# A change to a kernel

A Trainium2 kernel in Tile. Each change is traced through the code before it is run; then its result is given, and at the end why.

## The inputs

From the reference program:

~~~python
D_MODEL = 1024
BATCH = 1
SEQ = 256
DEPTH = 2
CHUNK = 64
Q_BLOCK = 128
EPS = 1e-6
NEG = -1e30
FOX_HEADS = 4
FOX_DIM = 64
DIFF_HEADS = 4
DIFF_QK = 64
DIFF_V = 2 * DIFF_QK
MLA_HEADS = 4
MLA_NOPE = 64
MLA_ROPE = 32
MLA_V = 64
MLA_Q_RANK = 256
MLA_KV_RANK = 128
ROPE_THETA = 10000.0
D_FF = 2816
CONV_W = 3
MIX_WIDTH = FOX_HEADS * FOX_DIM + DIFF_HEADS * DIFF_V + MLA_HEADS * MLA_V
IN_SIZES = (FOX_HEADS * FOX_DIM, FOX_HEADS * FOX_DIM, FOX_HEADS * FOX_DIM, FOX_HEADS,
            DIFF_HEADS * 2 * DIFF_QK, DIFF_HEADS * 2 * DIFF_QK, DIFF_HEADS * DIFF_V,
            MLA_Q_RANK, MLA_KV_RANK, MLA_ROPE)
IN_COLS = sum(IN_SIZES)
RET_HEAD_DIM = 128
RET_WIDTH = D_MODEL // 2
RET_HEADS = RET_WIDTH // RET_HEAD_DIM
HGRN_HEAD_DIM = 128
HGRN_WIDTH = D_MODEL - RET_WIDTH
HGRN_HEADS = HGRN_WIDTH // HGRN_HEAD_DIM
MIX_WIDTH_2 = RET_WIDTH + HGRN_WIDTH
IN_WIDTHS = [RET_WIDTH] * 4 + [HGRN_WIDTH] * 5
IN_COLS_2 = sum(IN_WIDTHS)
RET_CHUNK = 128
HGRN_CHUNK = 64
def setup_inputs(seed=0):
    out = dict(first_inputs(seed))
    for name, value in second_inputs(seed + 1).items():
        if name != "x":
            out[name + "_2"] = value
    return out
def setup_inputs(seed=0):
    import zlib
    import numpy as np
    out = dict(_drawn_inputs(seed))
    spreads = {}
    factors = {'q_norm_g': 8.0,
     'kv_norm_g': 6.026,
     'ret_norm_g_2': 3.542,
     'hgrn_norm_g_2': 3.692,
     'lower_bounds_2': 5.873,
     'norm2_g_2': 2.732,
     'final_norm_g_2': 2.824}
    for name, (base, spread) in spreads.items():
        noise = np.random.default_rng([zlib.crc32(name.encode()), seed]).standard_normal(out[name].shape)
        drawn = base * np.exp(spread * noise) if base else spread * noise
        out[name] = __import__('jax').numpy.asarray(drawn.astype(out[name].dtype))
    for name, factor in factors.items():
        out[name] = (out[name] * factor).astype(out[name].dtype)
    return out
~~~

## The kernel

This version passes the check below. Parts that the changes do not touch are left out, as marked.

~~~python
import math
from contextlib import ExitStack
import numpy as np
import concourse.bass as bass
import concourse.tile as tile
from concourse import mybir
from concourse._compat import with_exitstack
F32 = mybir.dt.float32
F32R = mybir.dt.float32r
U8 = mybir.dt.uint8
AF = mybir.ActivationFunctionType
OP = mybir.AluOpType
AX = mybir.AxisListType
PSUM = bass.MemoryType.PSUM
T = 256
D = 1024
KD = D // 128
DFF = 2816
NEG = -1e30
EPS = 1e-6
BIG = 3.0e38
R_LN1, R_LN2, R_DIFF, R_QN, R_KVN = 0, 16, 32, 34, 38
R_N1, R_N2, R_RET, R_HGRN, R_LB = 40, 56, 72, 80, 88
N_ROWS = 96
# ... lines 25 to 58 left out
def halves(n=2):
    return [(slice(i * 128, i * 128 + 128)) for i in range(n)]
def interleave(dense, chain):
    active, step, ready = [], 0, None
    chain = list(chain)
    if dense:
        ready = dense[0][0]()
    while step < len(dense) or active or chain:
        active = [g() for n, g in chain if n == step] + active
        chain = [(n, g) for n, g in chain if n > step]
        active = [g for g in active if next(g, StopIteration) is not StopIteration]
        if step < len(dense):
            now = ready
            if step + 1 < len(dense):
                ready = dense[step + 1][0]()
            dense[step][1](now)
        step += 1
class Net:
    def __init__(self, ctx, tc, a):
        self.ctx, self.tc, self.nc, self.a = ctx, tc, tc.nc, a
        self.C = self.pool(ctx, "consts")
        self.S = self.pool(ctx, "small", 8)
        self.pa = self.pool(ctx, "pacc", 4, space=PSUM)
        self.pm = self.pool(ctx, "pmm", 4, space=PSUM)
        self.n = 0
    def pool(self, ctx, name, bufs=1, **kw):
        return ctx.enter_context(self.tc.tile_pool(name=name, bufs=bufs, reuse_waits="tile", **kw))
    def nm(self, s):
        self.n += 1
        return f"{s}_{self.n}"
    def til(self, P, shape, tag, bufs=1, dt=F32):
        return P.tile(shape, dt, tag=tag, name=self.nm(tag), bufs=bufs)
    def acc(self):
        return self.pa.tile([128, 512], F32, tag="acc", name=self.nm("acc"))
    def mm(self):
        return self.pm.tile([128, 512], F32, tag="mm", name=self.nm("mm"))
    def small(self, n, tag="sm"):
        return self.S.tile([128, n], F32, tag=f"{tag}{n}", name=self.nm("sm"))
    def col(self, r):
        return self.pc[:, r:r + 1]
    def ring(self, ctx, name, size, **kw):
        self.RAW, self.ring_size, self.ring_next = self.pool(ctx, name, **kw), size, 0
    def raw(self, src, kc, n):
        t = self.RAW.tile([128, kc, n], F32, tag=f"raw{self.ring_next % self.ring_size}", name=self.nm("raw"))
        self.ring_next += 1
        self.nc.sync.dma_start(t, src)
        return t
    def split_w(self, src, kc, n):
        nc = self.nc
        raw = self.raw(src, kc, n)
        u = kc // 2
        parts = []
        for i in range(2):
            h = self.W.tile([128, u, n], F32R, tag="w", name=self.nm("wh"))
            l = self.W.tile([128, u, n], F32R, tag="w", name=self.nm("wl"))
            r = raw[:, i * u:i * u + u]
            nc.scalar.copy(h, r)
            nc.vector.tensor_sub(l, r, h.bitcast(F32))
            parts.append((h, l))
        return lambda k: (parts[k // u][0][:, k % u], parts[k // u][1][:, k % u])
    def split_x(self, h, l, src, scale=None):
        nc = self.nc
        if scale is None:
            nc.scalar.copy(h, src)
            nc.vector.tensor_sub(l, src, h.bitcast(F32))
        else:
            nc.scalar.activation(h, src, AF.Copy, scale=scale)
            nc.vector.scalar_tensor_tensor(l, src, scale, h.bitcast(F32), OP.mult, OP.subtract)
    def mm_T(self, out, w, ft, x, kc=8):
        nc = self.nc
        for k in range(kc):
            wh, wl = w(k)
            xh, xl = x(k)
            a, b = wh[:, ft * 128:ft * 128 + 128], wl[:, ft * 128:ft * 128 + 128]
            nc.tensor.matmul(out, lhsT=a, rhs=xh, start=k == 0, stop=False)
            nc.tensor.matmul(out, lhsT=a, rhs=xl, start=False, stop=False)
            nc.tensor.matmul(out, lhsT=b, rhs=xh, start=False, stop=k == kc - 1)
    def mm_tok(self, out, x, m, w, c0, n, start, stop):
        nc = self.nc
        (wh, wl), (xh, xl) = w, x
        a, b = xh[:, m * 128:m * 128 + 128], xl[:, m * 128:m * 128 + 128]
        nc.tensor.matmul(out, lhsT=a, rhs=wh[:, c0:c0 + n], start=start, stop=False)
        nc.tensor.matmul(out, lhsT=a, rhs=wl[:, c0:c0 + n], start=False, stop=False)
        nc.tensor.matmul(out, lhsT=b, rhs=wh[:, c0:c0 + n], start=False, stop=stop)
    def item_T(self, w_in, c0, X, done):
        def run(w):
            ps = self.acc()
            for ft in range(2):
                self.mm_T(ps[:, ft * T:ft * T + T], w, ft, X)
            done(ps)
        return [(lambda: self.split_w(w_in[:, c0:c0 + 256].rearrange("(k p) c -> p k c", p=128), 8, 256), run)]
    def items_tok(self, w_in, c0, n, X, done):
        acc = []
        def item(kk):
            def run(w):
                if kk == 0:
                    acc.extend(self.acc() for m in range(2))
                for k in range(4):
                    for m in range(2):
                        self.mm_tok(acc[m][:, :n], X(kk * 4 + k), m, w(k), 0, n, kk + k == 0, kk * 4 + k == 7)
                if kk == 1:
                    done(acc)
            return (lambda: self.split_w(w_in[kk * 512:kk * 512 + 512, c0:c0 + n]
                                         .rearrange("(k p) c -> p k c", p=128), 4, n), run)
        return [item(0), item(1)]
    def proj_T(self, w_in, c0, X):
        out = []
        interleave(self.item_T(w_in, c0, X, out.append), [])
        return out[0]
    def proj_tok(self, w_in, c0, n, X):
        out = []
        interleave(self.items_tok(w_in, c0, n, X, out.append), [])
        return out[0]
    def rpow(self, ms, k):
        r = self.small(k)
        self.nc.gpsimd.tensor_tensor(r, ms, self.mhalf[:, :k], OP.pow)
        return r
    def token_rstd(self, m, junk):
        nc = self.nc
        ss = self.small(2, "ss")
        for n in range(2):
            c = slice(n * 512, n * 512 + 512)
            nc.scalar.activation(junk[:, c], self.x[:, m, c], AF.Square, scale=D ** -0.5, accum_out=ss[:, n:n + 1])
        ms = self.small(1)
        nc.vector.scalar_tensor_tensor(ms, ss[:, 0:1], EPS, ss[:, 1:2], OP.add, OP.add)
        return self.rpow(ms, 1)
    def token_norm(self, P):
        nc = self.nc
        xs = self.til(P, [128, 2, D], "xs")
        for m in range(2):
            r = self.token_rstd(m, xs[:, m])
            for n in range(2):
                c = slice(n * 512, n * 512 + 512)
                nc.vector.tensor_scalar(xs[:, m, c], self.x[:, m, c], r, None, OP.mult)
        return xs
    def transposed(self, xs):
        for kk in range(KD // 2):
            ps = self.mm()
            for m in range(2):
                for j in range(2):
                    k = kk * 2 + j
                    self.nc.tensor.transpose(ps[:, j * T + m * 128:j * T + m * 128 + 128],
                                             xs[:, m, k * 128:k * 128 + 128], self.ident)
            for j in range(2):
                yield kk * 2 + j, ps[:, j * T:j * T + T]
    def norm_T(self, P, row):
        xs = self.token_norm(P)
        xh = self.til(P, [128, KD, T], "xh", dt=F32R)
        xl = self.til(P, [128, KD, T], "xl", dt=F32R)
        for k, ps in self.transposed(xs):
            self.split_x(xh[:, k], xl[:, k], ps, self.col(row + k))
        return lambda k: (xh[:, k], xl[:, k])
    def setup(self):
        nc, a, C = self.nc, self.a, self.C
        self.x = C.tile([128, 2, D], F32, name="x_res")
        for m in range(2):
            nc.sync.dma_start(self.x[:, m], a["x"][0, m * 128:m * 128 + 128, :])
        self.ident = C.tile([128, 128], F32, name="ident")
        nc.sync.dma_start(self.ident, a["ident"])
        self.mhalf = C.tile([128, 8], F32, name="mhalf")
        nc.vector.memset(self.mhalf, -0.5)
        self.pc = C.tile([128, N_ROWS], F32, name="pcols")
        with ExitStack() as st:
            R = self.pool(st, "rows")
            rows = R.tile([N_ROWS, 128], F32, name="rows")
            for j, (nme, r) in enumerate((("ln1_g", R_LN1), ("ln2_g", R_LN2), ("diff_norm_g", R_DIFF),
                                          ("q_norm_g", R_QN), ("kv_norm_g", R_KVN), ("norm1_g_2", R_N1),
                                          ("norm2_g_2", R_N2), ("ret_norm_g_2", R_RET), ("hgrn_norm_g_2", R_HGRN),
                                          ("lower_bounds_2", R_LB))):
                s = a[nme].rearrange("l (k p) -> (l k) p", p=128)
                (nc.scalar if j % 2 else nc.sync).dma_start(rows[r:r + s.shape[0]], s)
            ps = self.mm()
            nc.tensor.transpose(ps[:, :N_ROWS], rows, self.ident[:N_ROWS, :N_ROWS])
            nc.vector.tensor_copy(self.pc, ps[:, :N_ROWS])
    def const(self, P, name, shape, dt=F32):
        t = P.tile(shape, dt, name=f"c_{name}")
        self.nc.sync.dma_start(t, self.a[name])
        return t
    def setup_a(self, P):
# ... lines 238 to 244 left out
        lam = P.tile([128, 2, 4, 64], F32, name="lam_in")
        for j, nme in enumerate(("lam_q1", "lam_k1", "lam_q2", "lam_k2")):
            s = a[nme]
            q.dma_start(lam[:, :, j, :], bass.AP(tensor=s.tensor, offset=s.offset, ap=[[0, 128], [64, 2], [1, 64]]))
        fb = a["fgate_b"]
        self.fb = P.tile([128, 2, 4], F32, name="fgate_b")
        q.dma_start(self.fb, bass.AP(tensor=fb.tensor, offset=fb.offset, ap=[[0, 128], [4, 2], [1, 4]]))
        pr = P.tile([128, 2, 2, 64], F32, name="lam_pr")
        lv = lam.rearrange("p l (a b) d -> p l a b d", b=2)
        nc.vector.tensor_tensor(pr, lv[:, :, :, 0, :], lv[:, :, :, 1, :], OP.mult)
        sm = P.tile([128, 4], F32, name="lam_s")
        nc.vector.tensor_reduce(sm, pr.rearrange("p l a d -> p (l a) d"), AX.X, OP.add)
        ex = P.tile([128, 4], F32, name="lam_e")
        nc.scalar.activation(ex, sm, AF.Exp)
        exv = ex.rearrange("p (l a) -> p l a", a=2)
        self.lam = P.tile([128, 2], F32, name="lam")
        nc.vector.tensor_sub(self.lam, exv[:, :, 0], exv[:, :, 1])
        self.dg = P.tile([128, 2], F32, name="diff_g")
# ... lines 263 to 266 left out
    def setup_conv(self, P, A):
        nc, a = self.nc, self.a
        self.cv = P.tile([128, 2, 4, 44], F32, name="conv_cols")
        ps = self.mm()
        for l in range(2):
            crow = self.X.tile([44, 4, 128], F32, tag="xs", name=self.nm("crow"))
            nc.gpsimd.dma_start(crow[:, 0:3, :], a["conv_w"][l].rearrange("w (t p) -> t w p", p=128))
            nc.gpsimd.dma_start(crow[:, 3, :], a["conv_b"][l].rearrange("(t p) -> t p", p=128))
            for j in range(4):
                c = (l * 4 + j) * 44
                nc.tensor.transpose(ps[:, c:c + 44], crow[:, j, :], self.ident[:44, :44])
        nc.vector.tensor_copy(self.cv.rearrange("p a b c -> p (a b c)"), ps[:, :352])
    def softmax(self, A, ps, bias, tag):
        nc = self.nc
        ns = self.til(A, [128, 384], "ns", 3)
        mx = self.small(2, "mx")
        p = self.til(A, [128, 384], "p" + tag, 4 if tag == "0" else 3)
        rs = self.small(2, "rs")
        for m, (c, n) in enumerate(((0, 128), (128, 256))):
            nc.vector.tensor_tensor_reduce(ns[:, c:c + n], ps[:, c:c + n], bias[:, c:c + n], -1.0, BIG,
                                           OP.add, OP.min, accum_out=mx[:, m:m + 1])
            nc.scalar.activation(p[:, c:c + n], ns[:, c:c + n], AF.Exp, bias=mx[:, m:m + 1], scale=-1.0,
                                 accum_out=rs[:, m:m + 1])
        return p, rs
    def transpose_p(self, A, p):
        nc = self.nc
        ps = self.mm()
        for b in range(3):
            nc.tensor.transpose(ps[:, b * 128:b * 128 + 128], p[:, b * 128:b * 128 + 128], self.ident)
        pt = self.til(A, [128, 384], "pt", 3)
        nc.scalar.copy(pt, ps[:, :384])
        return pt
    def mixer_a(self, i, A, CA):
        nc, a = self.nc, self.a
        w_in = a["w_in"][i]
        X = self.norm_T(self.X, R_LN1 + i * 8)
        tile_ = lambda shape, tag, bufs=1, dt=F32: self.til(A, shape, tag, bufs, dt)
        QT = ((0, 128), (128, 256))
        o_pairs = {}
        def pair(k0):
            if k0 not in o_pairs:
                o_pairs[k0] = (self.til(self.X, [128, 2, T], "oh", 3, F32R), self.til(self.X, [128, 2, T], "ol", 3, F32R))
            return o_pairs[k0]
        wq = tile_([128, 2, 384], "wq")
        nc.sync.dma_start(wq, a["w_uq"][i].rearrange("(k p) c -> p k c", p=128))
# ... lines 312 to 316 left out
        kT = A.tile([96, 4, T], F32, tag="kT", name=self.nm("kT"))
        qT = A.tile([96, 4, T], F32, tag="qT", name=self.nm("qT"))
# ... lines 319 to 335 left out
        def latent():
# ... lines 337 to 349 left out
            for m in range(2):
# ... lines 351 to 356 left out
                self.rope_a_apply(A, qs[:, m, :, 64:96], pv[:, :, 64:96], 1, m, 4)
            for hh in range(2):
                ps = self.mm()
                for j in range(2):
                    nc.tensor.matmul(ps[0:64, j * T:j * T + T], lhsT=wkv[:, 2 * hh + j, 0, :], rhs=ckvT, start=True,
                                     stop=True)
                nc.scalar.copy(kT[0:64, 2 * hh:2 * hh + 2].rearrange("p a b -> p (a b)"), ps[0:64])
            yield
            for hh in range(2):
                ps = self.mm()
                for j in range(2):
                    for m in range(2):
                        c = (j * 2 + m) * 128
                        nc.tensor.transpose(ps[0:96, c:c + 128], qs[:, m, 2 * hh + j], self.ident)
                nc.vector.tensor_copy(qT[:, 2 * hh:2 * hh + 2].rearrange("p a b -> p (a b)"), ps[0:96])
            ps = self.mm()
            for m in range(2):
                nc.tensor.matmul(ps[:, m * 256:m * 256 + 256], lhsT=ckvT[:, m * 128:m * 128 + 128],
                                 rhs=wkv[:, :, 1, :], start=True, stop=True)
            nc.vector.tensor_copy(vm.rearrange("p a b -> p (a b)"), ps)
        dq, dk = tile_([128, 4, T], "dq"), tile_([128, 4, T], "dk")
        dv = tile_([128, 2, 512], "dv")
        def to_sb(dst, scale):
            return lambda ps: nc.scalar.activation(dst.rearrange("p a b -> p (a b)"), ps, AF.Copy, scale=scale)
        def dv_in(acc):
            for m in range(2):
                nc.scalar.copy(dv[:, m], acc[m])
            if i == 0:
                self.setup_conv(CA, A)
# ... lines 386 to 388 left out
        def fv_in(acc):
            for m in range(2):
                nc.vector.tensor_copy(fv[:, m], acc[m][:, :260])
        def fqk_in(dst, scale):
            def done(ps):
                for ft in range(2):
                    for j in range(2):
                        b = slice(64 * j, 64 * j + 64)
                        nc.scalar.activation(dst[b, 2 * ft + j], ps[b, ft * T:ft * T + T], AF.Copy, scale=scale)
            return done
        def gates():
            z, e = tile_([128, 2, 4], "z"), tile_([128, 2, 4], "e")
            nc.vector.tensor_tensor(z, fv[:, :, 256:260], self.fb[:, None, i, :].to_broadcast([128, 2, 4]), OP.add)
            nc.scalar.activation(e, z, AF.Abs)
            nc.scalar.activation(e, e, AF.Exp, scale=-1.0)
            nc.scalar.activation(e, e, AF.Ln, bias=1.0)
            nc.vector.tensor_scalar(z, z, 0.0, None, OP.min)
            nc.vector.tensor_sub(nlf, e, z)
            wc = self.til(self.X, [128, 2, 4, 128], "xs")
            nc.gpsimd.memset(wc, 0.0)
            for s in range(2):
                for pr in range(2):
                    for j in range(2):
                        base, b = 64 * (1 - j), s * 2 + pr
                        nc.gpsimd.tensor_copy(wc[:, :, b, base + s], nlf[:, :, 2 * pr + j])
                        nc.gpsimd.memset(wc[0:1, 0, b, base + 1 - s:base + 2 - s], -1.0 if s == 0 else 1.0)
            yield
            for s, dst in ((0, fk), (1, fq)):
                for pr in range(2):
                    ps = self.mm()
                    for m in range(2):
                        nc.tensor.matmul(ps[:, :T], lhsT=wc[:, m, s * 2 + pr], rhs=self.tri[:, m], start=m == 0,
                                         stop=m == 1)
                    for j in range(2):
                        b = slice(64 * (1 - j), 64 * (1 - j) + 64)
                        nc.vector.tensor_copy(dst[b, 2 * pr + j], ps[b, :T])
        def attend(k0, pr, q, k, bias, v):
            hs = (2 * pr, 2 * pr + 1)
            sm = []
            for h in hs:
                ps = self.mm()
                nc.tensor.matmul(ps[:, 0:128], lhsT=q(h)[:, 0:128], rhs=k(h)[:, 0:128], start=True, stop=True)
                nc.tensor.matmul(ps[:, 128:384], lhsT=q(h)[:, 128:256], rhs=k(h), start=True, stop=True)
                sm.append(self.softmax(A, ps, bias, "0"))
            yield
            pts = []
            for p, rs in sm:
                ri = self.small(2)
                nc.vector.reciprocal(ri, rs)
                for m, (c, n) in enumerate(QT):
                    nc.vector.tensor_scalar(p[:, c:c + n], p[:, c:c + n], ri[:, m:m + 1], None, OP.mult)
                pts.append(self.transpose_p(A, p))
            yield
            po = self.mm()
            for kb in range(2):
                for j, h in enumerate(hs):
                    nc.tensor.matmul(po[64 * j:64 * j + 64, kb * 128:T], lhsT=v(kb, h),
                                     rhs=pts[j][:, 2 * kb * 128:2 * kb * 128 + T - kb * 128],
                                     start=kb == 0, stop=kb == 1, tile_position=(0, 64 * j))
            oh, ol = pair(k0)
            self.split_x(oh[:, pr], ol[:, pr], po[:, :T])
        def attend_diff(h):
            P2 = []
            for j in range(2):
                ps = self.mm()
                qT_, kT_ = dq[64 * j:64 * j + 64, h], dk[64 * j:64 * j + 64, h]
                nc.tensor.matmul(ps[:, 0:128], lhsT=qT_[:, 0:128], rhs=kT_[:, 0:128], start=True, stop=True)
                nc.tensor.matmul(ps[:, 128:384], lhsT=qT_[:, 128:256], rhs=kT_, start=True, stop=True)
                P2.append(self.softmax(A, ps, self.alibi[:, h], str(j)))
            yield
            (p1, r1), (p2, r2) = P2
            i1, i2 = self.small(2), self.small(2)
            nc.vector.reciprocal(i1, r1)
            nc.vector.reciprocal(i2, r2)
            nc.vector.tensor_scalar(i2, i2, self.lam[:, i:i + 1], None, OP.mult)
            for m, (c, n) in enumerate(QT):
                nc.vector.tensor_scalar(p2[:, c:c + n], p2[:, c:c + n], i2[:, m:m + 1], None, OP.mult)
                nc.vector.scalar_tensor_tensor(p1[:, c:c + n], p1[:, c:c + n], i1[:, m:m + 1], p2[:, c:c + n],
                                               OP.mult, OP.subtract)
            pt = self.transpose_p(A, p1)
            yield
            po = self.mm()
            v = lambda m: dv[:, m, h * 128:h * 128 + 128]
            nc.tensor.matmul(po[:, 0:128], lhsT=pt[:, 0:128], rhs=v(0), start=True, stop=True)
            nc.tensor.matmul(po[:, 128:256], lhsT=pt[:, 128:256], rhs=v(0), start=True, stop=False)
            nc.tensor.matmul(po[:, 128:256], lhsT=pt[:, 256:384], rhs=v(1), start=False, stop=True)
            ss = self.small(2, "ss")
            od = tile_([128, 2, 128], "od", 2)
            for m in range(2):
                nc.scalar.activation(od[:, m], po[:, m * 128:m * 128 + 128], AF.Square, scale=128.0 ** -0.5,
                                     accum_out=ss[:, m:m + 1])
            nc.vector.tensor_copy(od.rearrange("p a b -> p (a b)"), po[:, :T])
            ms = self.small(2)
            nc.vector.tensor_scalar(ms, ss, EPS, None, OP.add)
            r = self.rpow(ms, 2)
            yield
            for m in range(2):
                nc.vector.tensor_scalar(od[:, m], od[:, m], r[:, m:m + 1], None, OP.mult)
            ps = self.mm()
            for m in range(2):
                nc.tensor.transpose(ps[:, m * 128:m * 128 + 128], od[:, m], self.ident)
            oh, ol = pair(2 + h // 2 * 2)
            self.split_x(oh[:, h % 2], ol[:, h % 2], ps[:, :T], self.dg[:, i:i + 1])
        mla = lambda pr: attend(6, pr, lambda h: qT[:, h], lambda h: kT[:, h], self.cmask,
                                lambda m, h: vm[:, m, h * 64:h * 64 + 64])
        fox = lambda pr: attend(0, pr, lambda h: fq[:, h], lambda h: fk[:, h], self.fmask,
                                lambda m, h: fv[:, m, h * 64:h * 64 + 64])
        dense = self.items_tok(w_in, 2308, 416, X, latent_in) + self.items_tok(w_in, 1796, 512, X, dv_in)
        for half in range(2):
            hs = slice(2 * half, 2 * half + 2)
            dense += self.item_T(w_in, 772 + 256 * half, X, to_sb(dq[:, hs], 0.125))
            dense += self.item_T(w_in, 1284 + 256 * half, X, to_sb(dk[:, hs], 1.0))
        dense += self.items_tok(w_in, 512, 260, X, fv_in)
        dense += self.item_T(w_in, 0, X, fqk_in(fq, 0.125)) + self.item_T(w_in, 256, X, fqk_in(fk, 1.0))
        dense += self.items_out(a["w_o"][i], pair, (6, 2, 4, 0))
        interleave(dense, [(2, latent)] + [(6 + pr, lambda pr=pr: mla(pr)) for pr in range(2)] +
                   [(7 + h, lambda h=h: attend_diff(h)) for h in range(4)] + [(10, gates)] +
                   [(12 + pr, lambda pr=pr: fox(pr)) for pr in range(2)])
    def items_out(self, w, pair, order):
        acc = []
        def item(j, k0):
            def run(ws):
                if j == 0:
                    acc.extend([self.acc() for n in range(2)] for m in range(2))
                oh, ol = pair(k0)
                self.tok_block(acc, lambda k: (oh[:, k], ol[:, k]), ws, j == 0, j == len(order) - 1)
            return (lambda: self.split_w(w[k0 * 128:k0 * 128 + 256, :].rearrange("(k p) c -> p k c", p=128), 2, D), run)
        return [item(j, k0) for j, k0 in enumerate(order)]
    def tok_block(self, acc, X, W, first, last):
        nc = self.nc
        if not last:
            for k in range(2):
                for m in range(2):
                    for n in range(2):
                        self.mm_tok(acc[m][n], X(k), m, W(k), n * 512, 512, first and k == 0, False)
            return
        for m in range(2):
            for n in range(2):
                for k in range(2):
                    self.mm_tok(acc[m][n], X(k), m, W(k), n * 512, 512, False, k == 1)
                xv = self.x[:, m, n * 512:n * 512 + 512]
                nc.vector.tensor_add(xv, xv, acc[m][n])
    def rope_a_apply(self, A, dst, src, which, m, nh):
        nc = self.nc
        tab = self.rope_a[:, which, m]
        bc = lambda c0, n: tab[:, None, c0:c0 + n].to_broadcast([128, nh, n])
        t = self.til(A, [128, nh, 32], f"rope{nh}", 2)
        nc.vector.tensor_tensor(t[:, :, 0:16], src[:, :, 16:32], bc(32, 16), OP.mult)
        nc.vector.tensor_tensor(t[:, :, 16:32], src[:, :, 0:16], bc(48, 16), OP.mult)
        nc.vector.tensor_tensor(dst, src, bc(0, 32), OP.mult)
        nc.vector.tensor_add(dst, dst, t)
    def ff_a(self, i, A):
        nc, a = self.nc, self.a
        w_up, w_down = a["w_up"][i], a["w_down"][i]
        X = self.norm_T(self.X, R_LN2 + i * 8)
        acc = [[self.acc() for n in range(2)] for m in range(2)]
        NB, LAG = DFF // 256, 2
        def up(b):
            ps, y = [], []
            for s in range(2):
                w = self.split_w(w_up[:, s * DFF + b * 256:s * DFF + b * 256 + 256]
                                 .rearrange("(k p) c -> p k c", p=128), 8, 256)
                ps.append(self.mm())
                for j in range(2):
                    self.mm_T(ps[s][:, j * T:j * T + T], w, j, X)
                y.append(self.til(A, [128, 2, T], f"y{s}", 2))
                for j in range(2):
                    ft = s * 22 + b * 2 + j
                    cw = lambda r: self.cv[:, i, r, ft:ft + 1]
                    pj, yj = ps[s][:, j * T:j * T + T], y[s][:, j]
                    nc.scalar.activation(yj, pj, AF.Identity, bias=cw(3), scale=cw(2))
                    for d in (1, 2):
                        nc.vector.scalar_tensor_tensor(yj[:, d:], pj[:, :T - d], cw(2 - d), yj[:, d:],
                                                       OP.mult, OP.add)
            hh = self.til(A, [128, 2, T], "hh", LAG + 1, F32R)
            hl = self.til(A, [128, 2, T], "hl", LAG + 1, F32R)
            nc.scalar.activation(y[0], y[0], AF.Silu)
            nc.vector.tensor_mul(y[1], y[0], y[1])
            self.split_x(hh, hl, y[1])
            return lambda k: (hh[:, k], hl[:, k])
        def down(b, H):
            w = self.split_w(w_down[b * 256:b * 256 + 256, :].rearrange("(k p) c -> p k c", p=128), 2, D)
            self.tok_block(acc, H, w, b == 0, b == NB - 1)
        H = {}
        for b in range(NB + LAG):
            if b < NB:
                H[b] = up(b)
            if b >= LAG:
                down(b - LAG, H.pop(b - LAG))
    def final_norm(self, P, g):
        nc = self.nc
        t = self.til(P, [128, 2, D], "xs")
        nc.gpsimd.dma_start(t[:, 0], bass.AP(tensor=g.tensor, offset=g.offset, ap=[[0, 128], [1, D]]))
        for m in range(2):
            r = self.token_rstd(m, t[:, 1])
            for n in range(2):
                c = slice(n * 512, n * 512 + 512)
                nc.vector.scalar_tensor_tensor(self.x[:, m, c], self.x[:, m, c], r, t[:, 0, c], OP.mult, OP.mult)
    def setup_b(self, P):
        nc = self.nc
        self.rope_b = self.const(P, "rope_b", [128, 2, T])
        self.perm = self.const(P, "perm", [128, 128])
        self.decay = self.const(P, "decay", [128, 4, 384])
        self.iota32 = self.const(P, "iota32", [128, 32])
        self.wr = P.tile([128, 2, KD, 16], F32, name="w_router")
        for l in range(2):
            nc.sync.dma_start(self.wr[:, l], self.a["w_router_2"][l].rearrange("(k p) e -> p k e", p=128))
        self.level = P.tile([128, 7, 128], U8, name="level")
        with ExitStack() as s:
            Q = self.pool(s, "level_rows")
            nc.vector.tensor_copy(self.level, self.const(Q, "level", [128, 7, 128]))
        lb = [self.pc[:, R_LB + 4 * l:R_LB + 4 * l + 4] for l in range(2)]
        mx = self.small(4)
        nc.vector.tensor_tensor(mx, lb[0], lb[1], OP.max)
        e = P.tile([128, 2, 4], F32, name="lb_e")
        for l in range(2):
            nc.vector.tensor_sub(e[:, l], lb[l], mx)
        nc.scalar.activation(e, e, AF.Exp)
        s = self.small(4)
        nc.vector.tensor_add(s, e[:, 0], e[:, 1])
        nc.vector.reciprocal(s, s)
        for l in range(2):
            nc.vector.tensor_mul(e[:, l], e[:, l], s)
        self.lb = P.tile([128, 4], F32, name="lb")
        nc.vector.tensor_add(self.lb, e[:, 0], e[:, 1])
        nc.vector.tensor_sub(self.lb, self.lb, e[:, 0])
        self.omlb = P.tile([128, 4], F32, name="omlb")
        nc.vector.tensor_scalar(self.omlb, self.lb, -1.0, 1.0, OP.mult, OP.add)
    def mixer_b(self, i, A):
        nc, a = self.nc, self.a
        w_in = a["w_in_2"][i]
        X = self.norm_T(self.X, R_N1 + i * 8)
        tile_ = lambda shape, tag, bufs=1, dt=F32: self.til(A, shape, tag, bufs, dt)
        cs = 128.0 ** -0.5
        TS = halves()
        o_pairs = {}
        def pair(k0):
            if k0 not in o_pairs:
                o_pairs[k0] = (self.til(self.X, [128, 2, T], "oh", 3, F32R), self.til(self.X, [128, 2, T], "ol", 3, F32R))
            return o_pairs[k0]
        ZQ, ZK = tile_([128, 2, 4, T], "ZQ"), tile_([128, 2, 4, T], "ZK")
        F = [tile_([128, 2, 4, T >> j], f"F{j % 2}") for j in range(7)]
        q2, ks = tile_([128, 4, T], "q2"), tile_([128, 4, T], "ks")
        AT = tile_([128, 2, 4, T], "AT")
        o = []
        def f_in(d, half):
            hs = slice(2 * half, 2 * half + 2)
            def done(ps):
                pv = ps.rearrange("p (h t) -> p h t", h=2)
                nc.scalar.activation(F[0][:, d, hs], pv, AF.Sigmoid)
                nc.scalar.activation(ZK[:, 1 - d, hs], pv, AF.Sigmoid, scale=-1.0)
                if i > 0:
                    for h in (2 * half, 2 * half + 1):
                        nc.vector.tensor_scalar(F[0][:, d, h], F[0][:, d, h], self.omlb[:, h:h + 1],
                                                self.lb[:, h:h + 1], OP.mult, OP.add)
                        nc.vector.tensor_scalar(ZK[:, 1 - d, h], ZK[:, 1 - d, h], self.omlb[:, h:h + 1], None,
                                                OP.mult)
            return done
        def q_in(half):
            hs = slice(2 * half, 2 * half + 2)
            def done(ps):
                sg = tile_([128, 512], "sg", 2)
                nc.scalar.activation(sg, ps, AF.Sigmoid)
                nc.gpsimd.tensor_tensor(ks[:, hs], ZK[:, 0, hs], ZK[:, 1, hs], OP.add)
                nc.vector.scalar_tensor_tensor(q2[:, hs].rearrange("p a b -> p (a b)"), ps, cs, sg, OP.mult, OP.mult)
                nc.vector.tensor_tensor(ZQ[:, :, hs], F[0][:, :, hs], q2[:, None, hs].to_broadcast([128, 2, 2, T]),
                                        OP.mult)
            return done
        def zview(z, off, n, step):
            zz = z.rearrange("p d h t -> p (d h t)")[:, off:off + 1]
            return bass.AP(tensor=zz.tensor, offset=zz.offset,
                           ap=[list(zz.ap[0]), [step + 4 * T, 2], [2 * step, n // (2 * step)], [1, step]])
        def recurrence():
            for m in range(2):
                ps = self.mm()
                for h in range(4):
                    nc.tensor.matmul(ps[:, h * 128:h * 128 + 128], lhsT=ks[:, h, TS[m]], rhs=q2[:, h, TS[m]],
                                     start=True, stop=True)
                nc.scalar.copy(AT[:, m, :, TS[m]], ps.rearrange("p (h t) -> p h t", h=4))
            for j in range(7):
                h_ = 1 << j
                iv = lambda v: v.rearrange("p (n two r) -> p two n r", two=2, r=h_)
                KC = tile_([128, 4, T], "KC", 2)
                nc.scalar.copy(iv(KC.rearrange("p h t -> p (h t)")), zview(ZK, 0, 4 * T, h_))
                for m in range(2):
                    ps = self.mm()
                    for h in range(4):
                        nc.tensor.matmul(iv(ps[:, h * 128:h * 128 + 128]), lhsT=KC[:, h, TS[m]],
                                         rhs=zview(ZQ, h * T + m * 128, 128, h_), start=True, stop=True)
                    nc.vector.copy_predicated(AT[:, m, :, TS[m]],
                                              self.level[:, None, j, :].to_broadcast([128, 4, 128]),
                                              ps.rearrange("p (h t) -> p h t", h=4))
                nh = 4 * T // (2 * h_)
                Fv = F[j].rearrange("p d h (n two) -> p d (h n) two", two=2)
                Qv = ZQ.rearrange("p d h t -> p d (h t)").rearrange("p d (n two r) -> p d n two r", two=2, r=h_)
                Kv = ZK.rearrange("p d h t -> p d (h t)").rearrange("p d (n two r) -> p d n two r", two=2, r=h_)
                for eng, dst, f in ((nc.gpsimd, Kv[:, 0, :, 0, :], Fv[:, 1, :, 1:2]),
                                    (nc.vector, Kv[:, 1, :, 1, :], Fv[:, 0, :, 0:1]),
                                    (nc.vector, Qv[:, 0, :, 0, :], Fv[:, 0, :, 1:2]),
# ... lines 688 to 693 left out
            for m in range(2):
                ps = self.mm()
                for h in range(4):
                    nc.tensor.matmul(ps[:, h * 128:h * 128 + 128], lhsT=ZK[:, m, h, TS[m]],
                                     rhs=ZQ[:, 1 - m, h, TS[1 - m]], start=True, stop=True)
                nc.scalar.copy(AT[:, m, :, TS[1 - m]], ps.rearrange("p (h t) -> p h t", h=4))
        def recurrence_out():
# ... lines 701 to 714 left out
        def recurrence_gate():
            for m in range(2):
                nc.vector.tensor_mul(o[0][:, m], o[0][:, m], val["hg"][:, m])
            yield
            for pr in range(2):
                ps = self.mm()
                oh, ol = pair(4 + 2 * pr)
                for j in range(2):
                    for m in range(2):
                        nc.tensor.transpose(ps[:, j * T + m * 128:j * T + m * 128 + 128],
                                            o[0][:, m, (2 * pr + j) * 128:(2 * pr + j) * 128 + 128], self.ident)
                    self.split_x(oh[:, j], ol[:, j], ps[:, j * T:j * T + T], self.col(R_HGRN + 4 * i + 2 * pr + j))
        rq, rk = tile_([128, 4, T], "rq"), tile_([128, 4, T], "rk")
        val = {}
        def rope_in(dst):
            def done(ps):
                raw = tile_([128, 512], "sg", 2)
                nc.scalar.copy(raw, ps)
                sw = self.mm()
                nc.tensor.matmul(sw, lhsT=self.perm, rhs=raw, start=True, stop=True)
                bc = lambda r: self.rope_b[:, None, r].to_broadcast([128, 2, T])
                tmp = tile_([128, 2, T], "tmp", 2)
                nc.vector.tensor_tensor(tmp, sw.rearrange("p (h t) -> p h t", h=2), bc(1), OP.mult)
                nc.vector.tensor_tensor(dst, raw.rearrange("p (h t) -> p h t", h=2), bc(0), OP.mult)
                nc.vector.tensor_add(dst, dst, tmp)
            return done
        def copy_in(name, tag):
            def done(acc):
                dst = val[name] = tile_([128, 2, 512], tag)
                for m in range(2):
                    nc.scalar.copy(dst[:, m], acc[m])
            return done
        def silu_in(name, tag):
            def done(acc):
                dst = val[name] = tile_([128, 2, 512], tag)
                for m in range(2):
                    nc.scalar.activation(dst[:, m], acc[m], AF.Sigmoid)
                    nc.vector.tensor_mul(dst[:, m], dst[:, m], acc[m])
            return done
        def retention(h):
            ps = self.mm()
            for s in range(2):
                nc.tensor.matmul(ps[:, s * T:s * T + T], lhsT=rk[:, h, TS[s]], rhs=rq[:, h], start=True, stop=True)
            ra = tile_([128, 2, T], "tmp", 2)
            for s in range(2):
# ... lines 760 to 780 left out
            for m in range(2):
                nc.tensor.transpose(ps[:, TS[m]], od[:, m], self.ident)
            oh, ol = pair(h // 2 * 2)
            self.split_x(oh[:, h % 2], ol[:, h % 2], ps[:, :T], self.col(R_RET + 4 * i + h))
        dense = []
        for d, c0 in ((1, 2560), (0, 3072)):
# ... lines 787 to 794 left out
        dense += self.items_tok(w_in, 1536, 512, X, silu_in("rg", "rg"))
        dense += self.items_tok(w_in, 3584, 512, X, copy_in("hv", "ks"))
        dense += self.items_tok(w_in, 4096, 512, X, silu_in("hg", "q2"))
        dense += self.items_out(a["w_out_2"][i], pair, (0, 2, 4, 6))
        interleave(dense, [(6, recurrence)] + [(14 + h, lambda h=h: retention(h)) for h in range(4)] +
                   [(17, recurrence_out), (18, recurrence_gate)])
    def experts(self, i, A):
        nc, a = self.nc, self.a
        tile_ = lambda shape, tag, bufs=1, dt=F32: self.til(A, shape, tag, bufs, dt)
        gc = lambda k: self.col(R_N2 + i * 8 + k)
        TS = halves()
        wr = self.wr[:, i]
        xs = self.token_norm(self.X)
        xT = self.til(self.X, [128, KD, T], "xe")
        for k, ps in self.transposed(xs):
            if k % 2:
                nc.scalar.activation(xT[:, k], ps, AF.Copy, scale=gc(k))
            else:
                nc.vector.tensor_scalar(xT[:, k], ps, gc(k), None, OP.mult)
        lp = self.mm()
        for k in range(KD):
            nc.tensor.matmul(lp[0:16, :T], lhsT=wr[:, k], rhs=xT[:, k], start=k == 0, stop=k == KD - 1)
        lT = A.tile([16, T], F32, tag="wk", name=self.nm("lT"))
# ... lines 818 to 822 left out
        nmx = self.small(2, "mx")
        nc.vector.tensor_reduce(nmx, lv, AX.X, OP.max, negate=True)
        af = tile_([128, 2, 16], "af")
        rs = self.small(2, "rs")
# ... lines 827 to 834 left out
        e16 = lambda tag, n=T: A.tile([16, n], F32, tag=tag, name=self.nm(tag))
# ... lines 836 to 847 left out
        nc.vector.tensor_scalar(pos.rearrange("p m e -> p (m e)"), ps[:, :32], -1.0, None, OP.add)
        oh = self.til(self.X, [128, 2, 16, 32], "onehot", dt=F32R)
        for m in range(2):
            nc.vector.tensor_tensor(oh[:, m], self.iota32[:, None, :].to_broadcast([128, 16, 32]),
                                    pos[:, m, :, None].to_broadcast([128, 16, 32]), OP.is_equal)
        xsh = self.til(self.X, [128, 2, D], "xh", dt=F32R)
# ... lines 854 to 858 left out
        for k in range(KD):
            ps = self.mm()
            for m in range(2):
                for s, x_ in enumerate((xsh, xsl)):
                    nc.tensor.matmul(ps, lhsT=x_[:, m, k * 128:k * 128 + 128],
                                     rhs=oh[:, m].rearrange("p e s -> p (e s)"), start=m + s == 0,
                                     stop=m + s == 2)
            if k % 2:
                nc.scalar.activation(xe[:, k], ps, AF.Copy, scale=gc(k))
            else:
                nc.vector.tensor_scalar(xe[:, k], ps, gc(k), None, OP.mult)
        pa = self.til(self.X, [128, 2, 16, 32], "xs")
        for m in range(2):
            nc.vector.tensor_tensor(pa[:, m], oh[:, m].bitcast(F32), af[:, m, :, None].to_broadcast([128, 16, 32]),
                                    OP.mult)
        gt = tile_([128, 4, T], "gt")
# ... lines 875 to 879 left out
        wg, wu, wd = a["w_gate_2"][i], a["w_up_2"][i], a["w_down_2"][i]
        def product(w, rows, lhs, acc, first, last):
            tl = [self.raw(w[e0:e0 + 2, rows, :].rearrange("e p f -> p e f"), 2, 1024) for e0 in (4 * g, 4 * g + 2)]
            for n in range(2):
                for e in range(4):
                    nc.tensor.matmul(acc[n][32 * e:32 * e + 32], lhsT=lhs(e),
                                     rhs=tl[e // 2][:, e % 2, n * 512:n * 512 + 512], start=first, stop=last,
                                     tile_position=(0, 32 * e))
        for g in range(4):
            G = [self.acc() for n in range(2)]
            U = [self.acc() for n in range(2)]
            for k in range(KD):
                rows = slice(k * 128, k * 128 + 128)
                xl = lambda e: xe[:, k, (4 * g + e) * 32:(4 * g + e) * 32 + 32]
                product(wg, rows, xl, G, k == 0, k == KD - 1)
                product(wu, rows, xl, U, k == 0, k == KD - 1)
# ... lines 896 to 906 left out
            Y = [self.mm() for n in range(2)]
            for f in range(8):
                product(wd, slice(f * 128, f * 128 + 128), lambda e: hT[:, f, 32 * e:32 * e + 32], Y, f == 0, f == 7)
            ye = tile_([128, 1024], "ye")
            for n in range(2):
                nc.scalar.copy(ye[:, n * 512:n * 512 + 512], Y[n])
            for m in range(2):
                for n in range(2):
                    ps = self.mm()
                    nc.tensor.matmul(ps, lhsT=gt[:, g, TS[m]], rhs=ye[:, n * 512:n * 512 + 512], start=True, stop=True)
                    xv = self.x[:, m, n * 512:n * 512 + 512]
                    nc.vector.tensor_add(xv, xv, ps)
    def weight_pools(self, ctx, name):
        self.ring(ctx, f"raw_{name}", 3, side="right")
        self.W = self.pool(ctx, f"split_{name}", 12, side="right")
    def run(self, out):
        nc = self.nc
        self.setup()
        with ExitStack() as sw:
            self.weight_pools(sw, "a")
            with ExitStack() as s:
                CA = self.pool(s, "consts_a")
                for i in range(2):
                    with ExitStack() as s2:
                        A = self.pool(s2, f"mix_a{i}")
                        self.X = self.pool(s2, f"mix_ax{i}")
                        self.mixer_a(i, A, CA)
                    with ExitStack() as s2:
                        A = self.pool(s2, f"ff_a{i}")
                        self.X = self.pool(s2, f"ff_ax{i}")
                        self.ff_a(i, A)
            s = self.ctx
            CB = self.pool(s, "consts_b")
            self.setup_b(CB)
            with ExitStack() as s2:
                self.final_norm(self.pool(s2, "norm_a"), self.a["final_g"])
            self.run_mixer_b(0)
        self.run_experts(0)
        with ExitStack() as sw:
            self.weight_pools(sw, "b")
            self.run_mixer_b(1)
        self.run_experts(1)
        with ExitStack() as s2:
            self.final_norm(self.pool(s2, "norm_b"), self.a["final_norm_g_2"])
        for m in range(2):
            nc.sync.dma_start(out[0, m * 128:m * 128 + 128], self.x[:, m])
    def run_mixer_b(self, i):
        with ExitStack() as s:
            A = self.pool(s, f"mix_b{i}")
            self.X = self.pool(s, f"mix_bx{i}")
            self.mixer_b(i, A)
    def run_experts(self, i):
        with ExitStack() as s:
            self.ring(s, f"raw_e{i}", 15)
            A = self.pool(s, f"exp_{i}")
            self.X = self.pool(s, f"exp_x{i}", side="right")
            self.experts(i, A)
@with_exitstack
def tile_kernel(ctx: ExitStack, tc: tile.TileContext, a, out):
    Net(ctx, tc, a).run(out)
_INS = ['x', 'ln1_g', 'w_in', 'fgate_b', 'lam_q1', 'lam_k1', 'lam_q2', 'lam_k2', 'diff_norm_g', 'q_norm_g', 'w_uq',
        'kv_norm_g', 'w_ukv', 'w_o', 'ln2_g', 'w_up', 'conv_w', 'conv_b', 'w_down', 'final_g', 'norm1_g_2', 'w_in_2',
        'ret_norm_g_2', 'hgrn_norm_g_2', 'w_out_2', 'lower_bounds_2', 'norm2_g_2', 'w_router_2', 'w_gate_2',
        'w_up_2', 'w_down_2', 'final_norm_g_2']
_OUT = ((1, 256, 1024), 'float32')
def kernel(**inputs):
    import concourse.bacc as _bacc
    from concourse.bass_utils import run_bass_kernel_spmd as _run
    nc = _bacc.Bacc("TRN2", target_bir_lowering=False, num_devices=1)
    arrays, args = {}, {}
    given = {name: np.ascontiguousarray(inputs[name]) for name in _INS}
    given.update(host_constants())
    for name, v in given.items():
        key = f"in_{name}_dram"
        arrays[key] = v
        args[name] = nc.dram_tensor(key, v.shape, mybir.dt.from_np(v.dtype), kind="ExternalInput").ap()
    out = nc.dram_tensor("out_0_dram", _OUT[0], mybir.dt.from_np(np.dtype(_OUT[1])), kind="ExternalOutput").ap()
    with tile.TileContext(nc, schedule_with_timeline_sim=True) as tc:
        tile_kernel(tc, args, out)
    r = _run(nc, [arrays], core_ids=[0])
    return r.results[0]["out_0_dram"]
~~~

## The check

Each version is built for the chip and then run in the instruction-level simulator with its race detector on. The run must end, and the outputs must be finite and agree with the reference within bounds. A version can fail by a data race, a semaphore race, a deadlock, NaN or inf, wrong values, a read of memory that it has not written, or a refusal by the build. The simulator fills memory that was never written with NaN and refuses most reads of bytes that still belong to an earlier tile. Tile gives a tile its slot at its first write; tiles of one tag take their slots in the order in which the code first writes them, while other ready work may be reordered; a deadlock over slots is found when the kernel is built.

## Change 1, to the kernel above

~~~diff
--- before.py
+++ after.py
@@ -503,29 +503,33 @@
         dense += self.items_out(a["w_o"][i], pair, (6, 2, 4, 0))
         interleave(dense, [(2, latent)] + [(6 + pr, lambda pr=pr: mla(pr)) for pr in range(2)] +
                    [(7 + h, lambda h=h: attend_diff(h)) for h in range(4)] + [(10, gates)] +
-                   [(12 + pr, lambda pr=pr: fox(pr)) for pr in range(2)])
+                   [(12, lambda pr=pr: fox(pr)) for pr in range(2)])
     def items_out(self, w, pair, order):
         acc = []
-        def item(j, k0):
+        def weights(k0):
+            return self.split_w(w[k0 * 128:k0 * 128 + 256, :].rearrange("(k p) c -> p k c", p=128), 2, D)
+        def item(j):
+            last = j == len(order) - 2
+            ks = order[j:] if last else order[j:j + 1]
             def run(ws):
                 if j == 0:
                     acc.extend([self.acc() for n in range(2)] for m in range(2))
-                oh, ol = pair(k0)
-                self.tok_block(acc, lambda k: (oh[:, k], ol[:, k]), ws, j == 0, j == len(order) - 1)
-            return (lambda: self.split_w(w[k0 * 128:k0 * 128 + 256, :].rearrange("(k p) c -> p k c", p=128), 2, D), run)
-        return [item(j, k0) for j, k0 in enumerate(order)]
-    def tok_block(self, acc, X, W, first, last):
-        nc = self.nc
+                self.tok_block(acc, [(pair(k0), w_) for k0, w_ in zip(ks, ws)], j == 0, last)
+            return (lambda: [weights(k0) for k0 in ks], run)
+        return [item(j) for j in range(len(order) - 1)]
+    def tok_block(self, acc, blocks, first, last):
+        nc = self.nc
+        prods = [((h[:, k], l[:, k]), w(k)) for (h, l), w in blocks for k in range(2)]
         if not last:
-            for k in range(2):
+            for j, (x, w) in enumerate(prods):
                 for m in range(2):
                     for n in range(2):
-                        self.mm_tok(acc[m][n], X(k), m, W(k), n * 512, 512, first and k == 0, False)
+                        self.mm_tok(acc[m][n], x, m, w, n * 512, 512, first and j == 0, False)
             return
         for m in range(2):
             for n in range(2):
-                for k in range(2):
-                    self.mm_tok(acc[m][n], X(k), m, W(k), n * 512, 512, False, k == 1)
+                for j, (x, w) in enumerate(prods):
+                    self.mm_tok(acc[m][n], x, m, w, n * 512, 512, False, j == len(prods) - 1)
                 xv = self.x[:, m, n * 512:n * 512 + 512]
                 nc.vector.tensor_add(xv, xv, acc[m][n])
     def rope_a_apply(self, A, dst, src, which, m, nh):
@@ -565,16 +569,15 @@
             nc.scalar.activation(y[0], y[0], AF.Silu)
             nc.vector.tensor_mul(y[1], y[0], y[1])
             self.split_x(hh, hl, y[1])
-            return lambda k: (hh[:, k], hl[:, k])
-        def down(b, H):
-            w = self.split_w(w_down[b * 256:b * 256 + 256, :].rearrange("(k p) c -> p k c", p=128), 2, D)
-            self.tok_block(acc, H, w, b == 0, b == NB - 1)
+            return hh, hl
+        def weights(b):
+            return self.split_w(w_down[b * 256:b * 256 + 256, :].rearrange("(k p) c -> p k c", p=128), 2, D)
         H = {}
-        for b in range(NB + LAG):
-            if b < NB:
-                H[b] = up(b)
+        for b in range(NB):
+            H[b] = up(b)
             if b >= LAG:
-                down(b - LAG, H.pop(b - LAG))
+                self.tok_block(acc, [(H.pop(b - LAG), weights(b - LAG))], b == LAG, False)
+        self.tok_block(acc, [(H[b], weights(b)) for b in (NB - 2, NB - 1)], False, True)
     def final_norm(self, P, g):
         nc = self.nc
         t = self.til(P, [128, 2, D], "xs")
~~~

### Trace

1. Hunks in order.
 - `mixer_a` chain: both `fox` generators start at step 12 instead of 12 and 13. Touches tags `p0`, `ns`, `pt`, `mm` and pair(0).
 - `items_out`: three items instead of four. The last one carries two pairs and two `split_w` results (8 tiles of tag `w`).
 - `tok_block`: takes a list of `((h, l), w)` blocks, flattened into `prods`. The start and stop flags are recomputed.
 - `ff_a`: `up` returns `hh, hl`. The loop runs to NB-1 = 10, and one closing call handles blocks 9 and 10.

2. Step numbers in `mixer_a`. Latent takes 0-1, dv 2-3, the dq/dk halves 4-7, fv 8-9, fq 10 and fk 11. The output items were 12-15 and are now 12 (pair 6), 13 (pair 2) and 14 (pairs 4 and 0), because `last = j == len(order) - 2` is j == 2 and `order[2:]` is (4, 0).

3. Is pair(0) complete before item 14 reads it? `attend` has two yields, so the fox stages run at 12, 13 and 14. `interleave` advances `active` before `dense[step][1](now)`. At step 14 both generators therefore execute `self.split_x(oh[:, pr], ol[:, pr], po[:, :T])`, for pr = 0 and 1, before the dense matmuls are emitted. With the old start of 13, fox(1) would have finished at 15, too late; the moved start is what closes this. Pair(4) comes from `attend_diff(2)`, started at 9 with its fourth stage at 12, and `attend_diff(3)`, finishing at 13.

4. May fox(1) start at 12? It reads `fq`, `fk` for heads 2 and 3. `fqk_in` ran in dense 10 and 11, and the second stage of `gates` ran at step 11. `fv` was written by dense 9. All of these writes are emitted before step 12.

5. Slots of `oh`/`ol`, 3 each. First writes go pair 6, 2, 4, 0. Pair(0) takes the slot of pair(6), whose last reader is item 12, emitted at step 12 before the write at 14. No dependence points forward.

6. Slots of `p0`, 4. Both fox generators hold two each at step 12, four in all. The `p0` of `attend_diff(3)` is consumed by its second stage at step 11 (`transpose_p(A, p1)`). Four fit. In the earlier version fox(1)'s first stage ran ahead of fox(0)'s second, so four were also live. Tag `ns` has 3 slots, and each tile ends at its own Exp, so it only rotates.

7. Slots of `pt`, 3. At step 13 fox(0) makes a and b, then fox(1) makes c and d, and the readers of a and b come only at step 14. Does d hang? The copy into d waits for a's release, which is the `po` matmul of fox(0). That matmul needs a, b, `fv` and one `mm` bank.
 - c takes a slot already freed: `attend_diff(3)` read its `pt` at step 12.
 - Of the 4 `mm` banks only d's transpose output stays held. The banks for a, b and c are freed by their own copies. The transpose bank of `attend_diff(3)` at step 13 is drained by its `split_x`, which writes pair(4), not `pt`.
 - Between d and that `po` stand the last stage of `attend_diff(3)`, the weight splits for item 14 and the matmuls of item 13. None of them reads d.
 So the wait graph has no cycle, and ready work may pass the waiting copy.

8. A check on step 7, since it relies on work emitted later. At step 8 `active` is [ad1, mla1, ad0, mla0]. mla1 makes two `pt` and ad0 one, while mla0 still holds two until its third stage, emitted last. That is five tiles over three slots with release by later code, in unchanged lines. The old fox order at step 14 (fox1 stage 2, then fox0 stage 3) had the same form. The new case only has more independent work in between.

9. Tag `w`, 12 slots, 4 tiles per `split_w`, each 4 KiB. At step 13 the prefetch writes 8 tiles while item 13 holds 4: exactly 12. The first four new tiles reuse the slots of item 11 and the next four those of item 12. Both sets of matmuls were emitted at steps 11 and 12. Had item 12 still been pending, 16 would have been needed; it is not. The `raw` ring of 3 is freed by each split's copy and subtract, so two consecutive raws rotate.

10. `mixer_b`. Some dense lines and parts of `retention`, `recurrence_out` and `recurrence` are left out. Items 0 and 1 keep their steps, as does item 2. Only the read of pair(6) moves one step earlier, into item 2. `recurrence_gate` writes pair(4) and pair(6) in one stage, `for pr in range(2)`, after its single yield, at step 19. Item 2 already had to follow that stage for pair(4), so pair(6) is written too. Pair(6) reuses pair(0)'s slot, whose reader is item 0. For `w`, the double prefetch happens while only item 1's four tiles are still unread in emitted code: 12 again.

11. `tok_block` values. `prods` gives `((h[:, k], l[:, k]), w(k))`, and `mm_tok(out, x, m, w, ...)` unpacks both pairs. For the first block, start holds only at j == 0. In the last call there are 4 products, start is always False and stop comes at j == 3. Every `acc[m][n]` is its own `[128, 512]` fp32 tile, one 2 KiB bank, so a start on one cannot clear another's written bits (the Trainium skill's PSUM page puts that clearing at bank granularity). The per-bank order of additions is unchanged, so rounding is the same.

12. Does the last call drop a product or add one twice? Mixer: blocks 6, 2, then 4 and 0, each 256 rows, 1024 rows in total. Feed-forward: at b = 2 block 0 is done with `b == LAG` as first; at b = 5 block 3; at b = 10 block 8. The closing call covers `(NB - 2, NB - 1)` = 9 and 10. Eleven blocks, each once.

13. `hh`/`hl` have 3 slots. up(2) makes the third and block 0 is then read. up(10) needs block 7's slot, read at b = 9. At the closing call only 9 and 10 are live. Its weights take 8 `w` slots, freed by up(10), whose matmuls precede them.

14. Reads of the accumulators: `nc.vector.tensor_add(xv, xv, acc[m][n])` still follows the stop matmul of the same bank and has one PSUM input. No pool size, tag shape or operand type grows.

15. Weighing. The riskiest new access is the fourth `pt` at step 13, closed by fox(0)'s `po` matmul not depending on that `pt` or on the copy into it. Next is the exactly full `w` tag, closed by item 12's matmuls being emitted before the double prefetch. Write order, flags and block coverage all hold, so the forecast is a pass, with residual doubt over slot scheduling.

Verdict before the run: it passes the check (chance of passing: 88 in 100).

### Result

The version passed the check.

## Why change 1 passed

A near version read memory that it had not written, or went out of bounds:

~~~text
RuntimeError: Attempt to read data for sbuf tensor oh_308_1451 (id: 257) accessed memory that's potentially conflicting with
  - oh_162_852 (line 90, id: 148)
~~~

From that version to this one:

~~~diff
--- before.py
+++ after.py
@@ -504,5 +504,5 @@
         interleave(dense, [(2, latent)] + [(6 + pr, lambda pr=pr: mla(pr)) for pr in range(2)] +
                    [(7 + h, lambda h=h: attend_diff(h)) for h in range(4)] + [(10, gates)] +
-                   [(12 + pr, lambda pr=pr: fox(pr)) for pr in range(2)])
+                   [(12, lambda pr=pr: fox(pr)) for pr in range(2)])
     def items_out(self, w, pair, order):
         acc = []
~~~

The easiest place to break was the last output item of `mixer_a`. The change merges pairs 4 and 0 into one item, so the dense list ends at step 14 and pair(0) is read one step earlier than before.

`attend` has two yields, and `interleave` advances `active` before it calls `dense[step][1](now)`. With `[(12, lambda pr=pr: fox(pr)) for pr in range(2)]` both generators reach `self.split_x(oh[:, pr], ol[:, pr], po[:, :T])` at step 14, ahead of the matmuls.

The near version kept `12 + pr`. There fox(1) was only in its second stage at step 14, and its write of `oh[:, 1]` came at step 15, after the read. Pair(0) is the fourth `oh` tile over 3 slots, so the unwritten half still held an older tile's bytes. The message says so: reading `oh_308_1451` conflicts with `oh_162_852`, likely pair(6)'s tile, the first of the four.

The deciding rule comes from the code and the check: a read emitted before its write gets no dependence on it. The earlier kernel was protected by a fourth output item at step 15.

On a chip. No chip run of this version is shown, and a pass in the simulator leaves that open.

The trace in hindsight. The forecast was right. Step 3 decided it: its words "With the old start of 13, fox(1) would have finished at 15, too late" are the near version's fault. No step is found false. The recount agrees: items 12 to 14, pair(0) written at 14, four `p0`, 8 + 4 = 12 `w` tiles, blocks 0 to 10 once each. Step 15 ranks the fourth `pt` as the riskiest access; the one failure shown lies instead in the read of pair(0), which step 3 had closed. The pass settles the doubts about `pt` and `w` slots, since a slot deadlock would have stopped the build. Step 10 rests partly on left-out `dense` lines of `mixer_b`.

To carry over. When work items are merged or dropped from a list interleaved with staged generators, recount the step at which each generator makes its last write, and check that it is emitted no later than the step of the item that reads it, ahead of that read.
